# A change to a kernel

A Trainium2 kernel in raw Bass. Each change is traced through the code before it is run; then its result is given, and at the end why.

## The inputs

From the reference program:

~~~python
D_MODEL = 1024
BATCH = 1
SEQ = 256
DEPTH = 2
N_A = DEPTH // 2
N_B = DEPTH - N_A
HEAD_DIM = 64
CHUNK = 128
N_SG = 12
SG_WIDTH = N_SG * HEAD_DIM
DIL_PAIRS = ((128, 1), (512, 4), (2048, 16))
HEADS_PER_DIL = 4
N_DIL_HEADS = HEADS_PER_DIL * len(DIL_PAIRS)
DIL_Q_WIDTH = N_DIL_HEADS * HEAD_DIM
DIL_OUT_WIDTH = HEADS_PER_DIL * HEAD_DIM
N_MEM = 256
MEM_HEADS = 4
MEM_WIDTH = MEM_HEADS * HEAD_DIM
N_EXPERTS = 16
N_EXPERT_GROUPS = 4
EXPERTS_PER_GROUP = N_EXPERTS // N_EXPERT_GROUPS
TOP_K = 2
D_EXPERT = 1024
MOE_BLOCK = 128
ALPHA = (2 * DEPTH) ** 0.25
BETA = (8 * DEPTH) ** -0.25
LN_EPS = 1e-5
ATT_SCALE = 1.0 / math.sqrt(HEAD_DIM)
RET_HEADS = 8
RET_DK = 64
RET_DV = 128
RET_CHUNK = 128
RET_THETA = 10000.0
DSA_HEADS = 8
DSA_DIM = 64
ROT_DIM = DSA_DIM // 4
ROPE_THETA = 500000.0
IDX_HEADS = 4
IDX_DIM = 64
TOPK_MAX = 256
Q_BLOCK = 128
RWKV_HEADS = 8
RWKV_DIM = 64
DECAY_LORA = 64
AAA_LORA = 64
GATE_LORA = 128
RWKV_GN_EPS = 64e-5
D_FF = 2816
RMS_EPS = 1e-6
def setup_inputs(seed=0):
    out = dict(first_inputs(seed))
    for name, value in second_inputs(seed + 1).items():
        if name != "x":
            out[name + "_2"] = value
    return out
def setup_inputs(seed=0):
    import zlib
    import numpy as np
    out = dict(_drawn_inputs(seed))
    spreads = {}
    factors = {'sg_ln_g': 7.659,
     'sg_ln_b': 3.231,
     'norm_ffa_2': 2.7,
     'rwkv_w2_2': 8.0,
     'rwkv_a0_2': 2.848,
     'rwkv_k_k_2': 26.378,
     'rwkv_k_a_2': 5.21,
     'rwkv_ln_w_2': 16.819,
     'rwkv_ln_b_2': 23.986,
     'norm_ffb_2': 4.198,
     'norm_final_2': 22.842}
    for name, (base, spread) in spreads.items():
        noise = np.random.default_rng([zlib.crc32(name.encode()), seed]).standard_normal(out[name].shape)
        drawn = base * np.exp(spread * noise) if base else spread * noise
        out[name] = __import__('jax').numpy.asarray(drawn.astype(out[name].dtype))
    for name, factor in factors.items():
        out[name] = (out[name] * factor).astype(out[name].dtype)
    return out
~~~

## The kernel

This version passes the check below. Parts that the changes do not touch are left out, as marked.

~~~python
from contextlib import ExitStack
import math
import numpy as np
import concourse.bass as bass
from concourse import mybir
F32 = mybir.dt.float32
F32R = mybir.dt.float32r
I32 = mybir.dt.int32
ALU = mybir.AluOpType
ACT = mybir.ActivationFunctionType
AX = mybir.AxisListType
P = 128
D = 1024
KC = D // P
SEQ = 256
T = SEQ // P
LAYERS = 2
# ... lines 18 to 20 left out
DIL_HEADS, DIL_OUT = 12, 4
# ... lines 22 to 24 left out
EXPERTS, GROUPS = 16, 4
CAP = 64
# ... lines 27 to 37 left out
SCALE = 1.0 / math.sqrt(HD)
NEG = -1e30
PAD_LOW = -3e38
MARK = 3e38
# ... lines 42 to 46 left out
BANKS = 4
# ... lines 48 to 77 left out
def constants():
    f = np.float32
    i = np.arange(P)
    s, t = i[:, None], i[None, :]
    one = {}
    one["ident"] = np.eye(P, dtype=f)
# ... lines 84 to 90 stand in the diff
    one["reldist"] = (k - q).astype(f).reshape(P, -1)
    for d in DILATIONS:
        ok = (k <= q) & ((q - k) % d == 0) & ((q - k) // d <= DIL_WINDOW)
        one[f"dil{d}"] = np.where(ok, 0.0, NEG).astype(f).reshape(P, -1)
# ... lines 95 to 114 left out
    two["decay"] = dec.astype(f).reshape(P, -1)
    two["causal"] = np.where(k <= q, 0.0, NEG).astype(f).reshape(P, -1)
    for name, rot, theta in (("ret", HD, 10000.0), ("rot", ROT, 500000.0)):
        inv = (f(theta) ** (-np.arange(0, rot, 2, dtype=f) / f(rot))).astype(f)
        ang = (np.arange(SEQ, dtype=f)[:, None] * inv[None, :]).astype(f)
# ... lines 120 to 125 stand in the diff
        for name, v in part.items():
            at[name] = (n, n + v.shape[1])
            n += v.shape[1]
            cols.append(np.ascontiguousarray(v, f))
        out.append((at, np.ascontiguousarray(np.concatenate(cols, 1))))
    return out
class Counter:
    def __init__(self, semaphore, step=1, start=0):
        self.semaphore, self.step, self.n, self.base = semaphore, step, start, 0
    def value(self, n):
        v = n * self.step
        return v if isinstance(self.base, int) and self.base == 0 else self.base + v
    def next(self, k=1):
        self.n += k
        return self.value(self.n)
    def peek(self):
        return self.value(self.n + 1)
class Ring:
    def __init__(self, size):
        self.size, self.n, self.rounds = size, 0, 0
    def take(self):
        place, turn = self.n % self.size, self.n // self.size
        self.n += 1
        return place, turn
    def value(self, turn, step=1):
        v = turn * step
        return v if isinstance(self.rounds, int) and self.rounds == 0 else self.rounds * step + v
def build(nc, a, out, regions=("A", "moe0", "B", "moe1", "two"), layers_two=LAYERS):
    (c1_at, _), (c2_at, _) = constants()
    NC = max(max(v[1] for v in c1_at.values()), max(v[1] for v in c2_at.values()))
    with ExitStack() as ctx:
        def sb(name, shape, dt=F32):
            return ctx.enter_context(nc.sbuf_tensor(name, shape, dt))
        def sem(name):
            return ctx.enter_context(nc.semaphore(name))
# ... lines 161 to 166 left out
        X = sb("x_tok", [P, T, D])
        XT, XH = sb_twice("x_chan", [P, KC, SEQ])
        H, H_parts = sb_twice("h_tok", [P, T, D])
        GB = sb("norm_gain_bias", [P, 2, D])
        C = sb("tables", [P, NC + 512])
        ARENA = 21760
        W, W_parts = sb_twice("arena", [P, ARENA])
        ps = ctx.enter_context(nc.psum_tensor("psum", [P, 8, 512], F32))
# ... lines 175 to 192 left out
        def tab(at, name, *shape):
            lo, hi = at[name]
            v = C[:, lo:hi]
            if shape:
                v = v.rearrange("p (a b) -> p a b", b=shape[-1])
            return v
        ident = tab(c1_at, "ident")
        def stage_semaphores(tag, slots):
            return ([sem(f"piece_full{b}{tag}") for b in range(BANKS)],
# ... lines 202 to 208 stand in the diff
        s_full, s_free, s_slot, s_acc_full, s_acc_free, s_used, s_v2p, s_a2p, s_v2a, s_a2v = SEMS["A"]
        def use(semaphores):
            nonlocal s_full, s_free, s_slot, s_acc_full, s_acc_free, s_used, s_v2p, s_a2p, s_v2a, s_a2v
            s_full, s_free, s_slot, s_acc_full, s_acc_free, s_used, s_v2p, s_a2p, s_v2a, s_a2v = semaphores
        s_aj = sem("sum_job_used")
        s_result = sem("result_in_x")
        s_nb = sem("passes_known")
        s_hi, s_split = sem("high_parts"), sem("weights_split")
        s_gates = sem("gates_full")
        s_half = sem("expert_rows_used")
        s_x, s_root_known = sem("tokens_ready"), sem("token_roots")
        s_exp = sem("sparse_exponentials")
# ... lines 221 to 230 stand in the diff
            def __init__(self, eng, name):
                self.e, self.name = eng, name
# ... lines 233 to 293 left out
            def high(self, in_h=False):
# ... lines 295 to 297 left out
                before = self.in_high.get(buf)
                self.in_high[buf] = self.jobs.n
                return buf, before
            def skip(self, k=1):
                self.pieces.n += k
            def take(self):
                return self.pieces.take()[0]
            def filled(self):
                return self.pieces.value((self.pieces.n - 1) // BANKS + 1)
            def emptied(self):
                return self.pieces.value((self.pieces.n - 1) // BANKS + 1)
            def read_out(self, n):
                return self.pieces.value(n // BANKS + 2)
# ... lines 311 to 318 left out
            def mm(self, *args, **kw):
                return nc.tensor.matmul(*args, **kw)
# ... lines 321 to 360 left out
        class Stream(Engine):
            before = None
# ... lines 363 to 376 left out
            def load(self, src, n, width):
                s, r = self.jobs.take()
                self.wait_slot(() if self.before is None else (s,))
                self.e.dma_start(ring[:, s, :n * width].rearrange("p (k n) -> p k n", n=width),
                                 src.rearrange("(k p) n -> p k n", p=P)).then_inc(s_slot[s], 16)
# ... lines 382 to 395 left out
        class Relay(Engine):
            def freed(self, jobs=1, pieces=1):
                for _ in range(pieces):
                    b, r = self.pieces.take()
                self.e.wait_ge(s_full[b], self.pieces.value(r + 1))
                self.jobs.n += jobs
                self.e.sem_inc(s_used, jobs)
            def pad(self):
# ... lines 404 to 406 left out
                if k:
                    b, r = (self.pieces.n - 1) % BANKS, (self.pieces.n - 1) // BANKS
                    self.e.wait_ge(s_full[b], self.pieces.value(r + 1))
                    self.jobs.n += k
                    self.e.sem_inc(s_used, k)
        class Lanes(Engine):
            def other_jobs(self, k):
                self.jobs.n += k
            def sync(self):
                self.e.drain()
            def pad(self, owner=False):
                while self.pieces.n % BANKS:
                    if owner:
                        b = self.take()
                        self.e.wait_ge(s_full[b], self.filled())
                        self.e.nop().then_inc(s_free[b], 1)
                    else:
# ... lines 424 to 436 stand in the diff
            elif len(shape) == 3:
                r = r.rearrange("p (a b c) -> p a b c", b=shape[1], c=shape[2])
            return r
# ... lines 440 to 446 left out
        CAT_L, X_L, MEM_H, MEM_L = (view(lo, KC, SEQ, of=W_parts) for lo in (3584, 5632, 0, 7680))
# ... lines 448 to 453 left out
        XG, PM, PG, PGT = lay(KC, P), lay(T, P), lay(T, P), lay(SEQ)
# ... lines 455 to 469 left out
        LSUM, MX, NMX, RCP = (tiny(DIL_HEADS, T) for _ in range(4))
        ST, MVAR, RSTD = tiny(T, 12, 6)[:, :, 0:4, :], tiny(T, 2), tiny(T)
        EPS, LNEPS, READY = tiny(1), tiny(1), tiny(1)
        SGB = tiny(N_SG)
        NORMS = (("ln1_g", 0), ("ln1_b", 0), ("ln1_g", 1), ("ln1_b", 1), ("ln2_g", 0), ("ln2_b", 0))
        NORM_COLS = tiny(len(NORMS) * KC)
        NORM_ROWS = sb("norm_rows", [len(NORMS) * KC, P])
# ... lines 477 to 485 stand in the diff
        LSE, LW = tiny(DIL_HEADS, T), tiny(DIL_HEADS, T)
        LM, LS4 = tiny(DIL_OUT, T), tiny(DIL_OUT, T)
        NPASS = sb("n_passes", [1, 1], I32)
        ones_t = tab(c1_at, "ones")
# ... lines 490 to 497 left out
        def flat(x):
            return x.rearrange("p a b -> p (a b)")
# ... lines 500 to 503 left out
        pe, v, s, g, sp = (Tensor(nc.tensor, "pe"), Lanes(nc.vector, "v"), Lanes(nc.scalar, "s"),
                           Relay(nc.gpsimd, "g"), Stream(nc.sync, "sp"))
# ... lines 506 to 508 left out
        def copy_channels(en, mine, dst, n_chunks, gain=None, bias=None):
            for i, c in enumerate(range(0, n_chunks, 2)):
# ... lines 511 to 516 left out
                for j in range(m):
                    src, o = ps[:, b, j * SEQ:(j + 1) * SEQ], dst[:, c + j, :]
                    if gain is not None:
# ... lines 520 to 522 left out
                        else:
                            last = nc.scalar.activation(o, src, ACT.Identity, scale=gain[:, c + j:c + j + 1],
                                                        bias=bias[:, c + j:c + j + 1])
                    elif mine:
                        last = nc.vector.tensor_copy(o, src)
# ... lines 528 to 537 stand in the diff
                        pe.e.wait_ge(s_free[b], pe.pieces.value((entry + i) // BANKS + 1))
                    for j in range(2):
                        c = 2 * i + j
                        last = nc.tensor.transpose(ps[:, b, j * SEQ + t * P:j * SEQ + (t + 1) * P],
                                                   src[:, t, c * P:(c + 1) * P], ident)
                    if t == T - 1:
                        last.then_inc(s_full[b], 1)
            return entry
        def chunk_ready(entry, k):
            if k % 2 == 0:
                pe.e.wait_ge(s_free[(entry + k // 2) % BANKS], pe.read_out(entry + k // 2))
        def pe_scores(heads, q, k, first_inc=None):
            for h in heads:
                b = pe.take()
                pe.e.wait_ge(s_free[b], pe.emptied())
# ... lines 553 to 558 left out
        def v_scores(heads, probs, bias=None, settle=True):
# ... lines 560 to 578 left out
            elif settle:
                for n in range(v.pieces.n - len(heads), v.pieces.n):
                    v.e.wait_ge(s_free[(n) % BANKS], v.read_out(n))
        def s_scores(heads, probs, bias=False):
            for h in heads:
                if bias:
# ... lines 585 to 587 left out
                    for t in range(T):
                        last = nc.scalar.activation(probs[:, h, t, :], BUF["scores"][:, i, t, :], ACT.Exp,
                                                    bias=NMX[:, h, t:t + 1], accum_out=LSUM[:, h, t:t + 1])
                    last.then_inc(s_a2v, 1)
                else:
# ... lines 593 to 595 left out
                    for t in range(T):
                        last = nc.scalar.activation(probs[:, h, t, :], ps[:, b, t * SEQ:(t + 1) * SEQ], ACT.Exp,
                                                    bias=NMX[:, h, t:t + 1], scale=SCALE,
# ... lines 599 to 607 left out
        def pe_values(heads, probs, val, out_head, first, final, bank0=4):
# ... lines 609 to 614 left out
            def values(h, i, n):
# ... lines 616 to 639 left out
        def v_norm(buf, n, eps, gain=None, bias=None):
# ... lines 641 to 678 left out
        def v_gain_and_bias(loads):
            v.e.wait_ge(s_load["gb"], 16 * loads)
            v.sync()
            for t in range(T):
                nc.vector.tensor_tensor(X[:, t, :], X[:, t, :], GB[:, 0, :], ALU.mult)
            v.sync()
            for t in range(T):
                nc.vector.tensor_tensor(X[:, t, :], X[:, t, :], GB[:, 1, :], ALU.add)
        def s_load_gb(gain, bias, n, wait=True):
# ... lines 688 to 738 left out
        def v_add_experts(l, between=None):
# ... lines 740 to 764 left out
        def pe_a():
# ... lines 766 to 768 left out
            mem, x = (MEM_H, MEM_L), (XH, X_L)
# ... lines 770 to 775 left out
            pe.e.wait_ge(s_free[done % BANKS], pe.read_out(done))
            for i in range(2 * SG // BLK):
# ... lines 778 to 782 left out
                if i == 1:
                    pe.e.wait_ge(s_load["sgw"], 32)
                    for i4 in range(2):
                        pe.transposes([(j * P, SGW[:, i4 * 4 + j, :], P, P) for j in range(4)])
                if i == 2:
                    pe.transposes([(j * P, SGW[:, 8 + j, :], P, P) for j in range(4)])
                    pe.e.wait_ge(s_load["norms"], 16 * len(NORMS))
# ... lines 790 to 793 left out
            pe.e.wait_ge(s_v2p, pe.c["v2p"].next())
            for i in range(3):
                b = pe.take()
                pe.e.wait_ge(s_free[b], pe.emptied())
# ... lines 798 to 802 left out
            pe.e.wait_ge(s_free[(q_piece) % BANKS], pe.read_out(q_piece))
# ... lines 804 to 806 left out
            pe.e.wait_ge(s_v2p, pe.c["v2p"].next())
            pe.to_channels(UG, 6)
            for n in range(3):
                pe.e.wait_ge(s_free[(pe.pieces.n - 1 - n) % BANKS], pe.read_out(pe.pieces.n - 1 - n))
            pe.e.wait_ge(s_acc_free, pe.c["accf"].peek())
# ... lines 812 to 814 left out
            for n in (pe.pieces.n - 2, pe.pieces.n - 1):
                pe.e.wait_ge(s_free[n % BANKS], pe.read_out(n))
# ... lines 817 to 825 stand in the diff
            copy_piece(s, MK[0])
            s_high(XH, None, 6)
# ... lines 828 to 844 left out
            s_part_high()
            s.skip(3)
# ... lines 847 to 852 stand in the diff
            s_root_table()
            s_part_high()
            s.skip(5)
        def v_a():
# ... lines 857 to 869 left out
            v.e.wait_ge(s_load["tables1"], 16)
# ... lines 871 to 889 left out
            v.e.wait_ge(s_load["gb"], 32)
# ... lines 891 to 910 left out
            nc.vector.nop().then_inc(s_v2p, 1)
# ... lines 912 to 916 left out
            nc.vector.tensor_tensor(CAT_L[:, 6:8, :], mem_out, f32(CAT_H[:, 6:8, :]), ALU.subtract).then_inc(s_acc_free, 1)
# ... lines 918 to 938 left out
        def sp_a():
            sp.blocks(a["w_mem_k"][0], 0, MEM_W)
            sp.e.wait_ge(s_load["mem"], 16)
            sp.blocks(a["w_mem_v"][0], 0, MEM_W)
            sp.blocks(a["w_in_a"], 0, (RAW - 2) * BLK)
            sp.e.dma_start(C[:, P:a["tables1"].shape[1]], a["tables1"][:, P:]).then_inc(s_load["tables1"], 16)
# ... lines 945 to 951 stand in the diff
            sp.blocks(a["w_in_a"], (RAW - 2) * BLK, 2 * SG + MEM_W)
            sp.blocks(a["w_mem_k"][1], 0, MEM_W)
# ... lines 954 to 958 left out
        def pe_score_pair(p, q, k):
            banks = []
            for _ in range(2):
                banks.append(pe.take())
                pe.e.wait_ge(s_free[banks[-1]], pe.emptied())
# ... lines 964 to 974 left out
        def pe_value_pair(p, turned, out, val, probs):
            for n in turned:
                pe.e.wait_ge(s_free[n % BANKS], pe.read_out(n))
# ... lines 978 to 981 left out
        def pe_b():
            pe.stage("B")
            entry = pe_turn_tokens(X)
# ... lines 985 to 990 left out
            pe.e.wait_ge(s_free[q_piece % BANKS], pe.read_out(q_piece))
# ... lines 992 to 1001 left out
            def values(p, turned):
# ... lines 1003 to 1055 left out
        def s_b():
# ... lines 1057 to 1060 left out
            gain, bias = norm_col("ln2_g", 0), norm_col("ln2_b", 0)
            for c in range(0, KC, 2):
                b = s.take()
                s.e.wait_ge(s_full[b], s.filled())
                for j in range(2):
                    last = nc.scalar.activation(XH[:, c + j, :], ps[:, b, j * SEQ:(j + 1) * SEQ], ACT.Identity,
                                                scale=gain[:, c + j:c + j + 1], bias=bias[:, c + j:c + j + 1])
# ... lines 1068 to 1125 left out
        def v_b():
# ... lines 1127 to 1241 left out
            nc.vector.tensor_tensor(flat(B_CAT_L[:, 2:4, :]), ps[:, 7, :], flat(f32(CAT_H[:, 2:4, :])),
                                    ALU.subtract).then_inc(s_acc_free, 1)
# ... lines 1244 to 1282 left out
            return {2: (None if l == 0 else 5, 4), 3: (2, 3)}.get(j, (None, None))
        def spare_loaded(l, i):
# ... lines 1285 to 1316 stand in the diff
                opened = [pe.take() for _ in range(2)]
                for b in opened:
                    pe.e.wait_ge(s_free[b], pe.emptied())
                return opened
            def step(j, opened, act, spares=(None, None)):
                rows = []
                for spare in spares:
# ... lines 1324 to 1327 left out
                    else:
                        pe.e.wait_ge(s_spare[spare], spare_loaded(l, spare))
# ... lines 1330 to 1341 left out
            def half_step(half, opened):
                rows = []
                for e in range(2):
                    slot = pe.job()
                    pe.e.wait_ge(s_slot[slot], pe.landed())
                    rows.append(COLUMN_ROWS[slot])
                for kk in range(2):
                    for e in range(2):
# ... lines 1350 to 1367 stand in the diff
                read(gathered[0])
                gate = two_pieces()
                step(0, gate, XG)
                return gate, gathered[1]
            def rest(begun, first=False):
                gate, second_half = begun
                up = two_pieces()
                step(0, up, XG)
                for j in range(1, 4):
                    if j == 2:
                        read(second_half)
                    step(j, gate, XG, (0, 1) if first and j == 3 else (None, None))
                    step(j, up, XG)
            def down(last=False, first=False):
                up_piece = pe.pieces.n - 2
                pe.e.wait_ge(s_v2p, pe.c["v2p"].next())
# ... lines 1384 to 1415 left out
                gate = begin(gathered)
                read_turned()
                for half in range(2):
                    read(down_piece + half)
# ... lines 1420 to 1432 stand in the diff
                    rest(down())
            loops(pe, l, later_pairs(pe), body)
            down(last=True)
        def s_moe(l):
            s.stage(f"moe{l}")
            s_stds()
            copy_channels(s, 0, XT, KC, norm_col("ln1_g", l), norm_col("ln1_b", l))
            s.e.wait_ge(s_v2a, s.c["v2a"].next())
            nc.scalar.activation(flat(PR), flat(LG), ACT.Exp).then_inc(s_a2v, 1)
            if l == 0:
                s_load_rows()
            s.skip(2)
            def evict(dst):
                b = s.take()
                s.e.wait_ge(s_full[b], s.filled())
                nc.scalar.activation(dst, ps[:, b, 0:dst.shape[1]], ACT.Copy).then_inc(s_free[b], 1)
            def pair(last):
# ... lines 1450 to 1459 left out
                for t in range(T):
                    evict(PGT[:, t * P:(t + 1) * P])
                evict(YD[:, 0:512])
                if last:
# ... lines 1464 to 1470 stand in the diff
            s_load_gb(a["ln2_g"][l], a["ln2_b"][l], D, wait=False)
# ... lines 1472 to 1476 left out
        def v_moe(l):
# ... lines 1478 to 1482 left out
            v_hat(1)
# ... lines 1484 to 1493 stand in the diff
            v.sync()
            def over_experts(x):
                return x.unsqueeze(2).broadcast_to([P, T, EXPERTS])
            nc.vector.tensor_tensor(LG[:, :, :], logits, over_experts(MX[:, 0, :]), ALU.subtract).then_inc(s_v2a, 1)
            v.sync()
            nc.vector.nop().then_inc(s_free[b], 1)
            v.e.wait_ge(s_a2v, v.c["a2v"].next())
            nc.vector.tensor_reduce(LSUM[:, 0, :], PR[:, :, :], AX.X, ALU.add)
# ... lines 1502 to 1511 stand in the diff
            nc.vector.tensor_tensor(TOP2[:, :, :], of[:, :, 0:2], of[:, :, 2:4], ALU.max)
# ... lines 1513 to 1518 left out
            v.sync()
# ... lines 1520 to 1566 stand in the diff
                cols = bass.ds(pr * 2, 2)
                nc.vector.tensor_copy(POS2[:, :, :], PSEL[:, :, cols])
                nc.vector.tensor_copy(GT2[:, :, :], GATES[:, :, cols])
                v.sync()
                nc.vector.tensor_scalar(PSEL[:, :, cols], POS2[:, :, :], -float(CAP), None, ALU.add)
                for t in range(T):
                    for e in range(2):
                        last = nc.vector.tensor_scalar(PM[:, t, e * CAP:(e + 1) * CAP], iota, POS2[:, t, e:e + 1],
                                                       None, ALU.is_equal)
                return last
# ... lines 1577 to 1582 left out
            def evict(dst):
                b = v.take()
                v.e.wait_ge(s_full[b], v.filled())
                nc.vector.tensor_copy(dst, ps[:, b, :]).then_inc(s_free[b], 1)
            def pair(i, last):
# ... lines 1588 to 1590 left out
                else:
                    gates_in_places()
                    v.sync()
                    places(later_pair(v, i + 1)).then_inc(s_v2p, 1)
                v.skip(2)
                for half in range(2):
# ... lines 1597 to 1599 left out
                    v.e.wait_ge(s_free[gate % BANKS], v.read_out(gate))
# ... lines 1601 to 1604 left out
                if not last:
                    evict(flat(XG[:, 4:8, :]))
                v.skip(T + 1)
                if last:
# ... lines 1609 to 1615 stand in the diff
            nc.vector.tensor_reduce(CNT[:, 4:5], CNT[:, 1:SEQ // CAP], AX.X, ALU.add)
# ... lines 1617 to 1623 stand in the diff
                    pair(i * 2 + (1 + k), False)
            loops(v, l, later_pairs(v), body)
            pair(PAIRS - 1, True)
        def g_moe(l):
            g.stage(f"moe{l}")
            g.skip(6 + 2)
            def steps_done(n, ring_jobs=2):
                for _ in range(n):
                    g.e.wait_ge(s_half, g.c["half"].next())
                    g.jobs.n += ring_jobs
                    if ring_jobs:
# ... lines 1635 to 1660 left out
        def sp_moe(l):
            sp.stage(f"moe{l}")
            used, old = sp.before
            def rows_of_expert(w, e, j, pr):
                src = a[w][l, bass.ds(pr * 2 + e, 1), j * 2 * P:(j + 1) * 2 * P, :]
                sp.e.lower_val(src.offset * 4)
                return src.rearrange("o (p k) n -> p (o k) n", p=P)
            def one(w, e, j, pr):
                sl, r = sp.jobs.take()
                src = rows_of_expert(w, e, j, pr)
                sp.wait_slot()
                sp.e.dma_start(EXPERT_ROWS[sl], src).then_inc(s_slot[sl], 16)
# ... lines 1673 to 1681 left out
            def spare(i, w, e, j):
                sp.e.dma_start(spare_rows(l)[i], rows_of_expert(w, e, j, 0)).then_inc(s_spare[i], 16)
            def spare_half(i, half, w, e, j):
                src = rows_of_expert(w, e, j, 0)[:, :, half * 512:(half + 1) * 512]
                sp.e.dma_start(spare_rows(l)[i][half], src).then_inc(s_spare[i], 16)
# ... lines 1687 to 1708 left out
            else:
# ... lines 1710 to 1714 left out
                sp.e.wait_ge(SEMS["B"][3], 1)
                first_turns(SLOTS + 1)
                sp.e.wait_ge(SEMS["B"][3], 2)
# ... lines 1718 to 1720 left out
            spare(0, "w_gate", 0, 3)
            spare(1, "w_gate", 1, 3)
            if l == 0:
# ... lines 1724 to 1737 stand in the diff
                sp.enter(f"moe{l}", (i, 1))
                for k in range(2):
# ... lines 1740 to 1743 left out
            for half in range(2):
                for e in range(2 * PAIRS - 2, 2 * PAIRS):
                    sl, r = sp.jobs.take()
                    src = a["w_down"][l, e, 3 * 2 * P:4 * 2 * P, half * 512:(half + 1) * 512]
                    sp.wait_slot()
                    sp.e.dma_start(COLUMN_ROWS[sl], src.rearrange("(p k) n -> p k n", p=P)).then_inc(s_slot[sl], 16)
# ... lines 1750 to 1775 left out
        IS, RL, WORKD, MASK = lay(T, SEQ), lay(T, SEQ), lay(T, SEQ), lay(T, SEQ)
# ... lines 1777 to 1804 left out
        def v_rms(between=None):
# ... lines 1806 to 1812 left out
        def s_rate(t):
# ... lines 1814 to 1816 left out
            nc.scalar.activation(RSTD[:, t:t + 1], SS[:, t:t + 1], ACT.Sqrt, bias=EPS[:, :],
                                 scale=1.0 / D).then_inc(s_root_known, 1)
# ... lines 1819 to 1823 left out
        def s_part_high(in_h=False):
            sl = s.job()
            buf, before = s.high(in_h)
# ... lines 1827 to 1853 left out
        def pe_tok(act, entry=None, first_inc=None, late=None):
# ... lines 1855 to 1876 left out
        def pe_chan(act, entry=None):
# ... lines 1878 to 1887 left out
        def s_high(dst, gain, n_chunks=KC, first=0):
# ... lines 1889 to 1895 left out
        def v_low(dst, high, gain, n_chunks=KC, first=0):
# ... lines 1897 to 1965 left out
        def s_ffn(gain, ahead=None):
# ... lines 1967 to 1988 left out
        def v_ffn(gain, ahead=None):
# ... lines 1990 to 2464 left out
        def pe_headsum(src, n_chunks=4):
# ... lines 2466 to 3143 left out
    (_, tables1), (_, tables2) = constants()
# ... lines 3145 to 3162 left out
~~~

## The check

Each version is built for the chip and then run in the instruction-level simulator with its race detector on. The run must end, and the outputs must be finite and agree with the reference within bounds. A version can fail by a data race, a semaphore race, a deadlock, NaN or inf, wrong values, a read of memory that it has not written, or a refusal by the build. The simulator fills memory that was never written with NaN and refuses most reads of bytes that still belong to an earlier tile. The race detector takes semaphore waits and drains, with what follows from them, as order. Queue order serves between TensorE's matmuls and transposes, except in the row-tile case below; on another engine it does not order a compute instruction's write after an earlier compute instruction's read, whatever the distance. It also counts as data races, when nothing orders them, two engines on one PSUM bank and 32-partition quadrant, reads included; two matmuls from different row tiles of one tiling mode into one bank and quadrant; and two Pool instructions in which different Q7 cores both read or both write the same 16 partitions, the cores being counted from each operand's start partition. A wait on an engine's compute instruction covers its earlier compute instructions. Most reads of SBUF or PSUM bytes last written under another tensor's name are refused, padding included.

## Change 1, to the kernel above

~~~diff
--- before.py
+++ after.py
@@ -84,7 +84,7 @@
     one["before"] = (s < t).astype(f)
     one["ones"] = np.ones((P, P), f)
     one["zeros"] = np.zeros((P, P), f)
-    one["iota"] = np.broadcast_to(np.arange(CAP, dtype=f), (P, CAP))
+    one["iota"] = np.broadcast_to(np.arange(CAP, dtype=f) + 1, (P, CAP))
     one["causal_qp"] = (s <= t).astype(f)
     q = (i[:, None, None] + P * np.arange(T)[None, :, None])
     k = np.arange(SEQ)[None, None, :]
@@ -120,6 +120,8 @@
         for fn, g in (("cos", np.cos), ("sin", np.sin)):
             v = g(ang.astype(np.float64)).astype(f).reshape(T, P, rot // 2).transpose(1, 0, 2)
             two[f"{name}_{fn}"] = v.reshape(P, -1)
+    row, col = i[:, None], np.arange(EXPERTS)[None, :]
+    one["group_sum"] = np.where(row < 96, row % 32 == col, row - 112 == col).astype(f)
     out = []
     for part in (one, two):
         at, n, cols = {}, 0, []
@@ -202,7 +204,8 @@
                     [sem(f"piece_free{b}{tag}") for b in range(BANKS)],
                     [sem(f"slot_loaded{s}{tag}") for s in range(slots)],
                     sem("acc_full" + tag), sem("acc_free" + tag), sem("slots_used" + tag),
-                    sem("vector_to_tensor" + tag), sem("scalar_to_tensor" + tag),
+                    sem("vector_to_tensor" + tag),
+                    sem(("expert_counts" if "moe" in tag else "scalar_to_tensor") + tag),
                     sem("vector_to_scalar" + tag), sem("scalar_to_vector" + tag))
         RING_OF = {"A": RAW, "moe0": EXPERT_SLOTS, "B": RAW, "moe1": EXPERT_SLOTS, "two": RAW}
         SEMS = {r: stage_semaphores("_" + r, slots) for r, slots in RING_OF.items()}
@@ -221,10 +224,11 @@
         s_factors = sem("dilated_factors_known")
         s_room = sem("arena_free_for_experts")
         s_routed = sem("channels_read_by_router")
+        s_counts = {l: SEMS[f"moe{l}"][7] for l in range(LAYERS)}
         s_gained = sem("gain_and_bias_read")
         s_spare = [sem(f"spare_rows_loaded{i}") for i in range(SPARES)]
         s_load = {n: sem(f"loaded_{n}") for n in
-                  ("norms", "x", "mem", "tables1", "tables2", "ident", "sgw", "router", "brouter", "gb", "rows", "lora", "w0")}
+                  ("norms", "x", "mem", "tables1", "tables2", "ident", "sgw", "router", "route_bias_cols", "gb", "rows", "lora", "w0")}
         s_out = sem("stored")
         block = ctx.enter_context(nc.Block())
         class Engine:
@@ -424,13 +428,13 @@
                         self.skip()
                 while self.jobs.n % self.jobs.size:
                     self.jobs.n += 1
-        small = sb("small", [P, 1152])
+        small = sb("small", [P, 1200])
         tiny_at = [0]
         def tiny(*shape):
             size = int(np.prod(shape))
             lo = tiny_at[0]
             tiny_at[0] += size
-            assert tiny_at[0] <= 1152
+            assert tiny_at[0] <= 1200
             r = small[:, lo:lo + size]
             if len(shape) == 2:
                 r = r.rearrange("p (a b) -> p a b", b=shape[1])
@@ -477,9 +481,12 @@
         TOP2, LOW2, BEST = tiny(T * GROUPS, 2), tiny(T * GROUPS, 2), tiny(T * GROUPS)
         SGBR = sb("sg_bias_rows", [N_SG, P])
         WR = sb("router_weights", [P, KC, EXPERTS])
+        WR_FLAT = WR.rearrange("p k n -> p (k n)")
+        LOGIT_PARTS = sb("logit_parts", [P, SEQ])
         BR = tiny(EXPERTS)
         LG, PR, SEL, E01, GATES, POS, PSEL = (tiny(T, EXPERTS) for _ in range(7))
-        GSUM, PAIR = tiny(T, 12), tiny(T, 4)
+        GSUM, PAIR, TOP_GROUP = tiny(T, 12), tiny(T, 4), tiny(T, 8)
+        GATHER_COLS = tiny(LAYERS * 2, KC)
         WORK, WORK2, TOP = tiny(T, 24), tiny(T, 24), tiny(T, 8)
         CNT = tiny(8)
         POS2, GT2 = tiny(T, 2), tiny(T, 2)
@@ -528,10 +535,12 @@
                     else:
                         last = nc.scalar.activation(o, src, ACT.Copy)
                 last.then_inc(s_free[b], 1)
-        def pe_turn_tokens(src=H, ready=None):
+        def pe_turn_tokens(src=H, ready=None, between=None):
             entry = pe.pieces.n
             banks = [pe.take() for _ in range(KC // 2)]
             for t in range(T):
+                if t and between is not None:
+                    between()
                 pe.e.wait_ge(ready or s_v2p, pe.c["x" if ready else "v2p"].next())
                 for i, b in enumerate(banks):
                     if t == 0:
@@ -817,9 +826,8 @@
         def s_a():
             s.e.dma_start(C[:, 0:P], a["tables1"][:, 0:P]).then_inc(s_load["ident"], 16)
             s.e.dma_start(H[:, :, :], a["mem"].rearrange("(t p) n -> p t n", p=P)).then_inc(s_load["mem"], 16)
+            s.e.dma_start(X[:, :, :], a["x"].rearrange("(t p) n -> p t n", p=P)).then_inc(s_load["x"], 16)
             s_part_high()
-            s.e.wait_ge(s_load["mem"], 16)
-            s.e.dma_start(X[:, :, :], a["x"].rearrange("(t p) n -> p t n", p=P)).then_inc(s_load["x"], 16)
             s_high(MEM_H, None)
             s_part_high()
             s_part_high()
@@ -847,6 +855,10 @@
             s_scores(MH, PRB)
             copy_piece(s, MV[1])
             s_values(MH)
+            for i in range(LAYERS):
+                for j, x in enumerate((a["ln1_g"], a["ln1_b"])):
+                    s.e.dma_start(GATHER_COLS[:, 2 * i + j, :].rearrange("p (j k) -> p j k", k=2),
+                                  x[i].rearrange("(j q k) -> q j k", q=P, k=2)).then_inc(s_load["route_bias_cols"], 16)
             s_load_gb(a["ln1_g"][0], a["ln1_b"][0], D)
             s_high(CAT_H, None, 6)
             s_part_high()
@@ -945,7 +957,7 @@
             sp.e.dma_start(SGW[:, :, :], a["sg_w"].rearrange("g p q -> p g q")).then_inc(s_load["sgw"], 16)
             sp.e.dma_start(SGBR[:, :], a["sg_b"]).then_inc(s_load["sgw"], 16)
             sp.e.dma_start(WR[:, :, :], a["w_router"].rearrange("(k p) n -> p k n", p=P)).then_inc(s_load["router"], 16)
-            sp.e.dma_start(BR[:, :], a["b_router"].partition_broadcast(P)).then_inc(s_load["brouter"], 16)
+            sp.e.dma_start(BR[:, :], a["b_router"].partition_broadcast(P)).then_inc(s_load["route_bias_cols"], 16)
             for i, (name, l) in enumerate(NORMS):
                 sp.e.dma_start(NORM_ROWS[i * KC:(i + 1) * KC, :], a[name][l:l + 1, :].rearrange("o (c p) -> (o c) p", p=P))\
                     .then_inc(s_load["norms"], 16)
@@ -1285,32 +1297,45 @@
             return {4: (32, 48)[l], 5: 16}.get(i, 16 * (l + 1))
         def pe_moe(l):
             pe.stage(f"moe{l}")
-            entry = pe_turn_tokens(X)
             pe.e.wait_ge(s_load["router"], 16)
             pe.e.wait_ge(s_load["tables1"], 16)
+            pe.e.wait_ge(s_acc_free, pe.c["accf"].next())
+            accumulators = [4, 5, 6, 7]
+            def clear(n):
+                for _ in range(n):
+                    pe.mm(ps[:, accumulators.pop(0), :], tab(c1_at, "zeros"), C[:, 0:512], start=True, stop=True)
+            def keep_busy(n):
+                b = pe.pieces.n % BANKS
+                pe.e.wait_ge(s_free[b], pe.pieces.value(pe.pieces.n // BANKS + 1))
+                for _ in range(n):
+                    pe.mm(ps[:, b, :], ident, C[:, 0:512], start=True, stop=True)
+            clear((1, 3)[l])
+            entry = pe_turn_tokens(X, between=lambda: clear((2, 1)[l]))
+            clear(len(accumulators))
             b = pe.take()
             pe.e.wait_ge(s_free[b], pe.emptied())
-            for t in range(T):
-                for k in range(KC):
-                    if t == 0:
-                        chunk_ready(entry, k)
-                    last = pe.mm(ps[:, b, t * EXPERTS:(t + 1) * EXPERTS], XT[:, k, t * P:(t + 1) * P], WR[:, k, :],
-                                 start=(k == 0), stop=(k == KC - 1))
+            for k in range(KC):
+                group = k % 4
+                cols = EXPERTS * (k - 1 if group == 3 else k)
+                chunk_ready(entry, k)
+                last = pe.mm(ps[32 * group:32 * group + 32, b, 256:512], WR_FLAT[:, cols:cols + 32], XT[:, k, :],
+                             start=(k < 4), stop=(k >= 4))
+            last.then_inc(s_routed, 1)
+            pe.e.wait_ge(s_v2p, pe.c["v2p"].next())
+            for t in range(T):
+                last = pe.mm(ps[:, b, t * EXPERTS:(t + 1) * EXPERTS], LOGIT_PARTS[:, t * P:(t + 1) * P],
+                             tab(c1_at, "group_sum"), start=True, stop=True)
             last.then_inc(s_full[b], 1)
-            pe.e.wait_ge(s_acc_free, pe.c["accf"].next())
-            zeros = tab(c1_at, "zeros")
-            for i in range(4):
-                last = pe.mm(ps[:, 4 + i, :], zeros, flat(XT[:, 0:2, :]), start=True, stop=True)
-            last.then_inc(s_routed, 1)
+            keep_busy(7)
             pe.e.wait_ge(s_v2p, pe.c["v2p"].next())
             b = pe.take()
             pe.e.wait_ge(s_free[b], pe.emptied())
             before = tab(c1_at, "before")
             pe.mm(ps[:, b, 0:16], before, E01[:, 0, :], start=True, stop=True)
             pe.mm(ps[:, b, 16:32], ones_t, E01[:, 0, :], start=True, stop=False)
-            pe.mm(ps[:, b, 16:32], before, E01[:, 1, :], start=False, stop=True)
+            pe.mm(ps[:, b, 16:32], before, E01[:, 1, :], start=False, stop=True).then_inc(s_full[b], 1)
             pe.mm(ps[:, b, 32:48], ones_t, E01[:, 0, :], start=True, stop=False)
-            pe.mm(ps[:, b, 32:48], ones_t, E01[:, 1, :], start=False, stop=True).then_inc(s_full[b], 1)
+            pe.mm(ps[:, b, 32:48], ones_t, E01[:, 1, :], start=False, stop=True).then_inc(s_counts[l], 1)
             def pair_rows(x, k):
                 return x.rearrange("p (j q k) -> p j k q", q=P, k=2)[:, k // 2, k % 2, :]
             def two_pieces():
@@ -1350,18 +1375,15 @@
                         last = pe.mm(ps[e * CAP:(e + 1) * CAP, opened[half], :], HT[:, 6 + kk, e * CAP:(e + 1) * CAP],
                                      rows[e][:, kk, :], start=False, stop=(kk == 1))
                 last.then_inc(s_full[opened[half]], 1)
-            def gather(i, piece=None):
-                if piece is None:
-                    pe.take()
-                    piece = pe.pieces.n - 1
-                b = piece % BANKS
-                pe.e.wait_ge(s_free[b], pe.pieces.value(piece // BANKS + 1))
+            def gather(i):
+                b = pe.take()
+                pe.e.wait_ge(s_free[b], pe.emptied())
                 for kk in range(4):
                     for t in range(T):
                         last = pe.mm(ps[:, b, kk * P:(kk + 1) * P], pair_rows(X[:, t, :], i * 4 + kk), PM[:, t, :],
                                      start=(t == 0), stop=(t == T - 1))
                 last.then_inc(s_full[b], 1)
-                return piece
+                return pe.pieces.n - 1
             def read(piece):
                 pe.e.wait_ge(s_free[piece % BANKS], pe.read_out(piece))
             def begin(gathered):
@@ -1420,13 +1442,9 @@
                     for t in range(T):
                         scatter(t, half)
                 return gate
+            keep_busy(2)
             pe.e.wait_ge(s_v2p, pe.c["v2p"].next())
-            first_half = gather(0)
-            pe.take()
-            second_half = pe.pieces.n - 1
-            begun = begin([first_half, second_half])
-            gather(1, second_half)
-            rest(begun, True)
+            rest(begin([gather(0), gather(1)]), True)
             rest(down(first=True))
             def body(i):
                 for _ in range(2):
@@ -1464,7 +1482,14 @@
                     evict(YD[:, 512:1024])
                 else:
                     s.skip()
-            evict(flat(XG[:, 0:4, :]))
+            b = s.take()
+            s.e.wait_ge(s_load["route_bias_cols"], 16 + 16 * 2 * LAYERS)
+            s.e.wait_ge(s_full[b], s.filled())
+            for k in range(4):
+                gain, bias = (GATHER_COLS[:, 2 * l + x, k:k + 1] for x in range(2))
+                last = nc.scalar.activation(XG[:, k, :], ps[:, b, k * P:(k + 1) * P], ACT.Identity,
+                                            scale=gain, bias=bias)
+            last.then_inc(s_free[b], 1)
             s.skip()
             pair(False)
             s.e.wait_ge(s_full[(s.pieces.n - 1) % BANKS], s.filled())
@@ -1484,10 +1509,11 @@
             copy_channels(v, 1, XT, KC, norm_col("ln1_g", l), norm_col("ln1_b", l))
             nc.vector.memset(GSUM[:, :, :], PAD_LOW)
             nc.vector.memset(WORK2[:, :, :], PAD_LOW)
-            v_gain_and_bias(4 + 4 * l)
-            v.sync()
-            nc.vector.nop().then_inc(s_gained, 1)
+            nc.vector.memset(TOP_GROUP[:, :, :], PAD_LOW)
+            v.sync()
             b = v.take()
+            v.e.wait_ge(s_routed, l + 1)
+            nc.vector.tensor_copy(LOGIT_PARTS[:, :], ps[:, b, 256:512]).then_inc(s_v2p, 1)
             v.e.wait_ge(s_full[b], v.filled())
             logits = ps[:, b, 0:T * EXPERTS].rearrange("p (t n) -> p t n", t=T)
             nc.vector.tensor_reduce(MX[:, 0, :], logits, AX.X, ALU.max)
@@ -1502,10 +1528,9 @@
             v.sync()
             nc.vector.reciprocal(RCP[:, 0, :], LSUM[:, 0, :])
             v.sync()
-            nc.vector.tensor_tensor(PR[:, :, :], PR[:, :, :], over_experts(RCP[:, 0, :]), ALU.mult)
-            v.sync()
-            v.e.wait_ge(s_load["brouter"], 16)
-            nc.vector.tensor_tensor(SEL[:, :, :], PR[:, :, :], BR.unsqueeze(1).broadcast_to([P, T, EXPERTS]), ALU.add)
+            v.e.wait_ge(s_load["route_bias_cols"], 16 + 16 * 2 * LAYERS)
+            for t in range(T):
+                nc.vector.scalar_tensor_tensor(SEL[:, t, :], PR[:, t, :], RCP[:, 0, t:t + 1], BR[:, :], ALU.mult, ALU.add)
             v.sync()
             of = SEL.rearrange("p t (g j) -> p (t g) j", g=GROUPS)
             gs = GSUM[:, :, 0:GROUPS]
@@ -1520,47 +1545,35 @@
             nc.vector.tensor_tensor(gs, BEST.rearrange("p (t g) -> p t g", t=T),
                                     LOW2[:, :, 1].rearrange("p (t g) -> p t g", t=T), ALU.max)
             v.sync()
-            def mark_best(values, n, best, out):
-                for t in range(T):
-                    nc.vector.max(TOP[:, t, :], values[:, t, :])
-                v.sync()
-                nc.vector.memset(TOP[:, :, best:8], PAD_LOW)
-                v.sync()
-                for t in range(T):
-                    nc.vector.match_replace(WORK[:, t, 0:n + 8], TOP[:, t, :], values[:, t, :], MARK)
-                v.sync()
-                return nc.vector.tensor_scalar(out, WORK[:, :, 0:n], MARK, None, ALU.is_equal)
-            mark_best(GSUM, GROUPS, 1, PAIR[:, :, :])
+            nc.vector.tensor_reduce(TOP_GROUP[:, :, 0], gs, AX.X, ALU.max)
+            v.sync()
+            for t in range(T):
+                nc.vector.match_replace(WORK[:, t, 0:GROUPS + 8], TOP_GROUP[:, t, :], GSUM[:, t, :], MARK)
+            v.sync()
+            nc.vector.tensor_scalar(PAIR[:, :, :], WORK[:, :, 0:GROUPS], MARK, -2 * NEG, ALU.is_equal, ALU.mult)
             v.sync()
             w2 = WORK2[:, :, 0:EXPERTS].rearrange("p t (g j) -> p t g j", g=GROUPS)
             sel = SEL.rearrange("p t (g j) -> p t g j", g=GROUPS)
-            in_best = PAIR.unsqueeze(3).broadcast_to([P, T, GROUPS, EXPERTS // GROUPS])
-            for t in range(T):
-                nc.vector.tensor_tensor(w2[:, t], sel[:, t], in_best[:, t], ALU.mult)
-            v.sync()
-            nc.vector.tensor_scalar(PAIR[:, :, :], PAIR[:, :, :], -NEG, NEG, ALU.mult, ALU.add)
-            v.sync()
-            for t in range(T):
-                nc.vector.tensor_tensor(w2[:, t], w2[:, t], in_best[:, t], ALU.add)
-            v.sync()
-            mark_best(WORK2, EXPERTS, 2, E01[:, :, :]).then_inc(s_v2p, 1)
+            room = PAIR.unsqueeze(3).broadcast_to([P, T, GROUPS, EXPERTS // GROUPS])
+            for t in range(T):
+                nc.vector.scalar_tensor_tensor(w2[:, t], room[:, t], NEG, sel[:, t], ALU.add, ALU.min)
+            v.sync()
+            for t in range(T):
+                nc.vector.max(TOP[:, t, :], WORK2[:, t, :])
+            v.sync()
+            nc.vector.memset(TOP[:, :, 2:8], PAD_LOW)
+            v.sync()
+            for t in range(T):
+                nc.vector.match_replace(WORK[:, t, :], TOP[:, t, :], WORK2[:, t, :], MARK)
+            v.sync()
+            nc.vector.tensor_scalar(E01[:, :, :], WORK[:, :, 0:EXPERTS], MARK, None, ALU.is_equal).then_inc(s_v2p, 1)
+            nc.vector.tensor_tensor(PR[:, :, :], PR[:, :, :], over_experts(RCP[:, 0, :]), ALU.mult)
             v.sync()
             nc.vector.tensor_tensor(GATES[:, :, :], PR[:, :, :], E01[:, :, :], ALU.mult)
-            nc.vector.tensor_scalar(POS[:, :, :], E01[:, :, :], 1e4, -1e4, ALU.mult, ALU.add)
-            v.sync()
-            nc.vector.tensor_reduce(LSUM[:, 0, :], GATES[:, :, :], AX.X, ALU.add)
-            v.sync()
-            nc.vector.reciprocal(RCP[:, 0, :], LSUM[:, 0, :])
-            v.sync()
-            for t in range(T):
-                nc.vector.tensor_scalar(GATES[:, t, :], GATES[:, t, :], RCP[:, 0, t:t + 1], None, ALU.mult)
             b = v.take()
             v.e.wait_ge(s_full[b], v.filled())
-            nc.vector.tensor_tensor(PSEL[:, :, :], ps[:, b, 0:32].rearrange("p (t n) -> p t n", t=T),
-                                    E01[:, :, :], ALU.mult)
-            nc.vector.tensor_reduce(CNT[:, 0:1], ps[:, b, 32:48], AX.X, ALU.max).then_inc(s_free[b], 1)
-            v.sync()
-            nc.vector.tensor_tensor(PSEL[:, :, :], PSEL[:, :, :], POS[:, :, :], ALU.add)
+            nc.vector.scalar_tensor_tensor(PSEL[:, :, :], ps[:, b, 0:32].rearrange("p (t n) -> p t n", t=T), 1.0,
+                                           E01[:, :, :], ALU.add, ALU.mult)
             v.sync()
             iota = tab(c1_at, "iota")
             def places(pr):
@@ -1609,7 +1622,23 @@
                     v.skip()
                 else:
                     evict(YD[:, 512:1024])
-            places(0).then_inc(s_v2p, 1)
+            for t in range(T):
+                for x in range(2):
+                    last = nc.vector.tensor_scalar(PM[:, t, x * CAP:(x + 1) * CAP], iota, PSEL[:, t, x:x + 1],
+                                                   None, ALU.is_equal)
+            last.then_inc(s_v2p, 1)
+            nc.vector.tensor_reduce(LSUM[:, 0, :], GATES[:, :, :], AX.X, ALU.add)
+            nc.vector.tensor_copy(POS2[:, :, :], PSEL[:, :, 0:2])
+            v.sync()
+            nc.vector.reciprocal(RCP[:, 0, :], LSUM[:, 0, :])
+            nc.vector.tensor_scalar(PSEL[:, :, 0:2], POS2[:, :, :], -float(CAP), None, ALU.add)
+            v.sync()
+            for t in range(T):
+                nc.vector.tensor_scalar(GATES[:, t, :], GATES[:, t, :], RCP[:, 0, t:t + 1], None, ALU.mult)
+            v.e.wait_ge(s_counts[l], 1)
+            nc.vector.tensor_reduce(CNT[:, 0:1], ps[:, b, 32:48], AX.X, ALU.max).then_inc(s_free[b], 1)
+            v.sync()
+            nc.vector.tensor_copy(GT2[:, :, :], GATES[:, :, 0:2])
             for m in range(1, SEQ // CAP):
                 nc.vector.tensor_scalar(CNT[:, m:m + 1], CNT[:, 0:1], float(m * CAP), None, ALU.is_gt)
             v.sync()
@@ -1617,7 +1646,17 @@
             v.sync()
             nc.vector.tensor_copy(NPASS[0:1, 0:1], CNT[0:1, 4:5]).then_inc(s_nb, 1)
             v.skip()
-            evict(flat(XG[:, 4:8, :]))
+            b = v.take()
+            v.e.wait_ge(s_load["route_bias_cols"], 16 + 16 * 2 * LAYERS)
+            v.e.wait_ge(s_full[b], v.filled())
+            for k in range(4):
+                gain, bias = (GATHER_COLS[:, 2 * l + x, 4 + k:5 + k] for x in range(2))
+                last = nc.vector.tensor_scalar(XG[:, 4 + k, :], ps[:, b, k * P:(k + 1) * P], gain, bias,
+                                               ALU.mult, ALU.add)
+            last.then_inc(s_free[b], 1)
+            v_gain_and_bias(4 + 4 * l)
+            v.sync()
+            nc.vector.nop().then_inc(s_gained, 1)
             pair(0, False)
             def body(i):
                 for k in range(2):
@@ -1724,14 +1763,15 @@
                 spare_half(4, 1, "w_down", 1, 2)
             for sl in range(SLOTS + 4, EXPERT_SLOTS - 1):
                 first_turn(sl)
-            sp.e.wait_ge(s_gained, l + 1)
-            spare(3, "w_down", 1, 3)
             sp.e.wait_ge(s_routed, l + 1)
             first_turn(EXPERT_SLOTS - 1)
             for j in (1, 2):
                 for e, i in enumerate(down_spares(l, j)):
                     if i is None:
                         one("w_down", e, j, 0)
+                if j == 1:
+                    sp.e.wait_ge(s_gained, l + 1)
+                    spare(3, "w_down", 1, 3)
             gate_and_up(1)
             steps = later_pairs(sp)
             with sp.e.Fori(0, steps) as i:
~~~

### Trace

1. The hunks, in order.
- Tables: `iota` becomes 1..64; a new table `group_sum` [128,16] is added to part one.
- Semaphores: slot 7 of a moe stage is named `expert_counts`; `s_counts[l]` picks it; `brouter` becomes `route_bias_cols`.
- `small` grows from 1152 to 1200 columns; new names are `WR_FLAT`, `LOGIT_PARTS`, `TOP_GROUP`, `GATHER_COLS`.
- `pe_turn_tokens` gains a `between` hook.
- `s_a`: the x load is no longer held behind `mem`; four DMAs fill `GATHER_COLS`. `sp_a`: `BR` counts on `route_bias_cols`.
- `pe_moe`: accumulators 4..7 are cleared earlier, `keep_busy` is added, the router runs in four column tiles, the increments of `s_routed` and `s_full` move, and one of `s_counts` is added.
- `gather` is simplified; both first gathers precede `begin`.
- `s_moe` and `v_moe`: the first gather gets gain and bias on eviction; the routing arithmetic is shortened; gates and counts come after the first `PM`; `v_gain_and_bias` moves later.
- `sp_moe`: the load of spare 3 moves after the j = 1 loads.

2. Does the 1-based `iota` still select the right rows? `PSEL` is now `(ps + 1.0) * E01`: rank + 1 for a chosen token and 0 otherwise. `iota` holds 1..64, so 0 never matches, and subtracting `CAP` per pass keeps unchosen entries at or below 0. Ranks 0, 63 and 64 match column 0, column 63, and column 0 of the next pass. The printed uses agree.

3. Router tiling. For k = 0, columns 0:32 go to partitions 0:32; for k = 3, `cols = 16 * 2`, columns 32:64 go to partitions 96:128; for k = 7, columns 96:128, the end of the 128 columns of `WR_FLAT`. In groups 0 to 2 the wanted weights are the first 16 rows, which `row % 32 == col` picks; in group 3 they are rows 112..127, which `row - 112 == col` picks. The unwanted rows are finite and are multiplied by zero.
Does `start=(k < 4)` erase another group's sum? The Trainium skill (PSUM) states that `first_mm` clears bits over one bank and only the quadrants written, so each of the four starts touches its own quadrant, and k = 4..7 accumulate.

4. `LOGIT_PARTS` handoff. PE increments `s_routed` on the k = 7 matmul; V waits `s_routed >= l + 1`, copies `ps[:, b, 256:512]` and increments `s_v2p` on completion; PE waits for that before writing columns 0:32 of the same bank. V's next read waits `s_full[b]`, incremented by the t = 1 logit matmul. Every change of engine on this bank has a wait.

5. Piece numbers, with the stage starting at a multiple of four: turns take 0..3, the router piece 4 (bank 0), the counts piece 5 (bank 1), the gathers 6 and 7 (banks 2 and 3). V takes 4 and 5, skips 6, takes 7. S skips 4 and 5, takes 6, skips 7. `keep_busy(7)` uses bank 1 and waits for the same value that piece 5 will need; `keep_busy(2)` does so for bank 2. Neither raises `s_full`, so no reader is released by them.

6. The counts piece on bank 1, where the increments were split. PE now issues:
`pe.mm(ps[:, b, 16:32], before, E01[:, 1, :], start=False, stop=True).then_inc(s_full[b], 1)`
then `pe.mm(ps[:, b, 32:48], ones_t, E01[:, 0, :], start=True, stop=False)`
and `pe.mm(ps[:, b, 32:48], ones_t, E01[:, 1, :], ...).then_inc(s_counts[l], 1)`.
V does `v.e.wait_ge(s_full[b], v.filled())` and then `scalar_tensor_tensor(PSEL[:, :, :], ps[:, b, 0:32]...)`. It waits on `s_counts[l]` only much later, ahead of `CNT[:, 0:1]`.
Are the fourth and fifth matmuls ordered against V's read of columns 0:32? V is released by the third matmul. The last two follow it on PE with no wait on V in between, and V has not waited on them. The columns differ, but all are in bank 1 and all 128 partitions, so all four quadrants are shared. The Trainium skill's PSUM page says engines must be kept apart by bank and quadrant, not by address, and that disjoint columns still collide. The pair is unordered in both layers. In the version before, `s_full` was raised by the fifth matmul, which closed this.

7. Could another wait order that pair after all? PE's next wait is the `keep_busy(2)` one on `s_free`, then `s_v2p`, both after the fifth matmul. V's drains concern its own queue only. The later `s_counts` wait protects the read of 32:48, not the earlier read of 0:32. Nothing in the printed lines orders it.

8. Remaining routing. `TOP_GROUP` is filled with `PAD_LOW`, then its column 0 with the best group, with drains between. `PAIR` is 2e30 or 0; adding `NEG` gives 1e30 or -1e30, and `min` with `SEL` keeps the best group's scores. `WORK2` keeps its 8 padded columns, 16 + 8 = 24, the width of `WORK`. The multiply of `PR` after the `E01` increment writes nothing that PE reads there.

9. First gather and `X`. Raw rows are gathered and scaled on eviction. `GATHER_COLS` column 2j + k of partition q holds channel 256j + 2q + k, as `pair_rows` does. Empty places receive the bias, but their `PG` columns are zero, so nothing of them is scattered to a token. V changes `X` only after `s_full` of piece 7, whose matmul follows piece 6 on PE. Later gathers wait `s_v2p` raised after the gain. The load count is 16 for `BR` plus 4 × 16, exactly the 80 waited for.

10. Does spare 3 now block? `sp` waits `s_gained` after the j = 1 loads; V raises it after evicting piece 7, and both gathers come before PE's first expert step, so they need no weight rows. The printed part has no cycle. `tiny` grows by 16 + 32 = 48, exactly the added room. The increments of the moe stage's `acc_free` are in left-out lines, so the earlier accumulator wait cannot be settled there.

11. Weighing: the arithmetic and the piece counting hold. The split of the counts piece leaves two TensorE writes and a VectorE read on one PSUM bank and quadrant with no order, on every schedule. The forecast is a data race reported in moe0, on the counts bank.

Verdict before the run: it fails with a data race (chance of passing: 7 in 100).

### Result

The version failed with a data race.

~~~text
PsumBankConflict: PSUM bank conflict (core 0): DVE READ(psum) and the earlier PE WRITE(psum) both use PSUM bank 1, partitions 0-31, and nothing orders them: the earlier instruction is PE instruction #864 and engine DVE is only synchronized with PE instructions through #862.
Prior Instruction I-1023 :  PE Matmult out=[dt.float32@psum_set+544:[[4096, 128], [1, 16]]] in=[dt.float32@small_set+477:[[1200, 128], [1, 16]], dt.float32@tables_set+256:[[4832, 128], [1, 128]]] start_tensor_calc=False stop_tensor_calc=True tile_size=(128, 128) tile_position=(0, 0)  update:S[expert_counts_moe0]++1
Current Instruction I-16653 : DVE TensorScalarPtr wait:S[piece_full1_moe0]>=2 out=[dt.float32@small_set+557:[[1200, 128], [1, 32]]] in=[dt.float32@psum_set+512:[[4096, 128], [1, 32]], 1, dt.float32@small_set+461:[[1200, 128], [1, 32]]] op0=AluOpType.add reverse0=False op1=AluOpType.mult reverse1=False apply_transpose=False is_tensor_scalar_addr=False is_scalar_tensor_tensor=True is_tensor_tensor_scan=False negate_second_output=False 
~~~

## Trying a fix

Step 6 found it: PE #864, the `expert_counts_moe0` matmul at 544, is unordered with DVE's read at 512 in bank 1, covered only through #862. Issuing both count matmuls behind PE's `s_v2p` wait for the first `PM` orders them after that read, keeping ranks early.

~~~diff
--- before.py
+++ after.py
@@ -1335,6 +1335,4 @@
             pe.mm(ps[:, b, 16:32], ones_t, E01[:, 0, :], start=True, stop=False)
             pe.mm(ps[:, b, 16:32], before, E01[:, 1, :], start=False, stop=True).then_inc(s_full[b], 1)
-            pe.mm(ps[:, b, 32:48], ones_t, E01[:, 0, :], start=True, stop=False)
-            pe.mm(ps[:, b, 32:48], ones_t, E01[:, 1, :], start=False, stop=True).then_inc(s_counts[l], 1)
             def pair_rows(x, k):
                 return x.rearrange("p (j q k) -> p j k q", q=P, k=2)[:, k // 2, k % 2, :]
@@ -1445,4 +1443,6 @@
             keep_busy(2)
             pe.e.wait_ge(s_v2p, pe.c["v2p"].next())
+            pe.mm(ps[:, b, 32:48], ones_t, E01[:, 0, :], start=True, stop=False)
+            pe.mm(ps[:, b, 32:48], ones_t, E01[:, 1, :], start=False, stop=True).then_inc(s_counts[l], 1)
             rest(begin([gather(0), gather(1)]), True)
             rest(down(first=True))
~~~

V drains after reading the ranks and before the `PM` writes that raise `s_v2p`, so the moved matmuls follow the read; `s_counts[l]` orders the later count read. Bank 1 stays held until `s_free`, no counter changes, and PE needs nothing that V produces after its count wait. `keep_busy(2)` writes bank 2 only. The remaining risk is a second fault in moe1 or in left-out lines, such as the earlier accumulator wait. Chance of passing: 85 in 100.

The patched version passed the check.

The pass confirms that the count matmuls, moved behind the `s_v2p` wait, are ordered after the rank read; the patched version was not run on a chip. It cures the fault and keeps the early ranks, but gives up running the counts beside `PM`. "PE needs nothing that V produces after its count wait" is false: piece 9 needs bank 1's `s_free`, raised after that wait. PE raises `s_counts[l]` before needing it. A separate piece for the counts, in another bank, is another way to keep the two apart, but the piece counts of `pe`, `v`, `s` and `g` would have to change with it.

## Why change 1 failed

The rule comes from the check: two engines on one PSUM bank and 32-partition quadrant must be ordered, even at disjoint columns. Before the change, the single increment on the last counts matmul protected these lines.

A chip would be exposed too: the Trainium skill's PSUM page says an overlap raises `PSUM_COLLISION` and mostly corrupts the read. Whether these short matmuls would overlap it was not run.

The trace in hindsight. The forecast of failure was right, and for the real cause. Step 6 decided it. Step 5's number for the counts piece is confirmed by the message: piece 5 is bank 1, waited for at value 2. Step 7 is confirmed by "only synchronized with PE instructions through #862".

Step 10 left the accumulator wait open because its increments are in left-out lines, and step 9's claim about later gathers rests partly on left-out lines. The patched version keeps that wait, the gathers from raw `X` and the later spare 3 load, and it passed, so none of them fails the check in this version. No run tested any of them alone.

To carry over. When a completion increment is moved to an earlier matmul of a group so a reader can start sooner, list the matmuls left behind it. Check that each one that writes a PSUM bank and quadrant which the released engine reads or writes, whatever the columns, is ordered before or after that access by some other wait.
